# A change to a kernel

A Trainium2 kernel in raw Bass. Each change is traced through the code before it is run; then its result is given, and at the end why.

## The inputs

From the reference program:

~~~python
D_MODEL = 1024
BATCH = 1
SEQ = 256
DEPTH = 2
MEM_LEN = 256
HEAD_DIM = 64
N_SELF_HEADS = 12
N_KV_HEADS_SWA = 3
N_CROSS_HEADS = 4
SWA_WINDOW = 128
BLOCK = 128
ROPE_THETA = 10000.0
D_FF = 3584
N_EXPERTS = 8
TOP_K = 2
RMS_EPS = 1e-6
N_MIXERS = 2
MAX_START = 4096
SELF_W = N_SELF_HEADS * HEAD_DIM
KV_W_SWA = N_KV_HEADS_SWA * HEAD_DIM
CROSS_W = N_CROSS_HEADS * HEAD_DIM
IN_W_SWA = SELF_W + 2 * KV_W_SWA + CROSS_W
IN_W_SB = 3 * SELF_W + CROSS_W
MIX_W = SELF_W + CROSS_W
kernel_name = "hybrid_swa_stickbreak_memx_moe"
_drawn_inputs = setup_inputs
def setup_inputs(seed: int = 0) -> dict:
    key = jax.random.key(seed)
    ks = jax.random.split(key, 32)
    f32 = jnp.float32
    def nrm(k, shape, fan_in):
        return jax.random.normal(k, shape, f32) * (fan_in ** -0.5)
    def gain(k):
        return 1.0 + 0.05 * jax.random.normal(k, (D_MODEL,), f32)
    x = jax.random.normal(ks[0], (BATCH, SEQ, D_MODEL), f32)
    mem = jax.random.normal(ks[1], (BATCH, MEM_LEN, D_MODEL), f32)
    start = jax.random.randint(ks[2], (BATCH, 1), 0, MAX_START, dtype=jnp.int32)
    positions = start + jnp.arange(SEQ, dtype=jnp.int32)[None, :]
    return {
        "x": x,
        "mem": mem,
        "positions": positions,
        "l0_attn_pre_g": gain(ks[3]),
        "l0_mem_g": gain(ks[4]),
        "l0_w_in": nrm(ks[5], (D_MODEL, IN_W_SWA), D_MODEL),
        "l0_w_mem_kv": nrm(ks[6], (D_MODEL, 2 * CROSS_W), D_MODEL),
        "l0_sinks": 0.5 * jax.random.normal(ks[7], (N_SELF_HEADS,), f32),
        "l0_w_out": nrm(ks[8], (MIX_W, D_MODEL), MIX_W),
        "l0_attn_post_g": gain(ks[9]),
        "l0_ffn_pre_g": gain(ks[10]),
        "l0_w_gate": nrm(ks[11], (D_MODEL, D_FF), D_MODEL),
        "l0_w_up": nrm(ks[12], (D_MODEL, D_FF), D_MODEL),
        "l0_w_down": nrm(ks[13], (D_FF, D_MODEL), D_FF),
        "l0_ffn_post_g": gain(ks[14]),
        "l1_attn_pre_g": gain(ks[15]),
        "l1_mem_g": gain(ks[16]),
        "l1_w_in": nrm(ks[17], (D_MODEL, IN_W_SB), D_MODEL),
        "l1_w_mem_kv": nrm(ks[18], (D_MODEL, 2 * CROSS_W), D_MODEL),
        "l1_w_out": nrm(ks[19], (MIX_W, D_MODEL), MIX_W),
        "l1_attn_post_g": gain(ks[20]),
        "l1_ffn_pre_g": gain(ks[21]),
        "l1_w_router": nrm(ks[22], (D_MODEL, N_EXPERTS), D_MODEL),
        "l1_w_gate": nrm(ks[23], (N_EXPERTS, D_MODEL, D_FF), D_MODEL),
        "l1_w_up": nrm(ks[24], (N_EXPERTS, D_MODEL, D_FF), D_MODEL),
        "l1_w_down": nrm(ks[25], (N_EXPERTS, D_FF, D_MODEL), D_FF),
        "l1_ffn_post_g": gain(ks[26]),
    }
def setup_inputs(seed=0):
    import zlib
    import numpy as np
    out = dict(_drawn_inputs(seed))
    spreads = {}
    factors = {'l1_mem_g': 8.0}
    for name, (base, spread) in spreads.items():
        noise = np.random.default_rng([zlib.crc32(name.encode()), seed]).standard_normal(out[name].shape)
        drawn = base * np.exp(spread * noise) if base else spread * noise
        out[name] = __import__('jax').numpy.asarray(drawn.astype(out[name].dtype))
    for name, factor in factors.items():
        out[name] = (out[name] * factor).astype(out[name].dtype)
    return out
~~~

## The kernel

This version passes the check below. Parts that the changes do not touch are left out, as marked.

~~~python
from contextlib import ExitStack
import concourse.bass as bass
from concourse import mybir
P = 128
D = 1024
KD = D // P
S = 256
NT = S // P
HD = 64
NH = 12
NKV = 3
NC = 4
GQ = NH // NKV
MEM = 256
FF = 3584
FB = 512
NB = FF // FB
CB = FB // P
NE = 8
CAP = P
MAX_JOBS = NE + NE // 2 - 1
NJ = MAX_JOBS + 1
SLOTS = 2 * S
TABLED = 16 * 2 * NT
EPS = 1e-6
SCALE = HD ** -0.5
THETA = 10000.0
PW = KD * FB // 2
RAW = 6
CUT = 3
NPC = 6 * NB
NEG = -1.0e30
BIG = 3.0e38
TWO_PI = 6.283185307179586
# ... lines 35 to 37 left out
ROUND = 12582912.0
ALU = mybir.AluOpType
ACT = mybir.ActivationFunctionType
AX = mybir.AxisListType
# ... lines 42 to 46 left out
NORMS = ["l0_mem_g", "l0_attn_pre_g", "l0_attn_post_g", "l0_ffn_pre_g", "l1_mem_g", "l0_ffn_post_g",
         "l1_attn_pre_g", "l1_attn_post_g", "l1_ffn_pre_g", "l1_ffn_post_g"]
MEM0, PRE0, POST0, FPRE0, MEM1, FPOST0, PRE1, POST1, FPRE1, FPOST1 = range(len(NORMS))
NORM_ORDER = [(MEM0, 0), (MEM0, 1), (PRE0, 0), (PRE0, 1), (POST0, 0), (FPRE0, 0), (POST0, 1), (FPRE0, 1),
              (MEM1, 0), (MEM1, 1), (FPOST0, 0), (PRE1, 0), (FPOST0, 1), (PRE1, 1),
              (POST1, 0), (POST1, 1), (FPRE1, 0), (FPRE1, 1), (FPOST1, 0), (FPOST1, 1)]
NORM_COUNT = {x: n + 1 for n, x in enumerate(NORM_ORDER)}
NG = 2
PAIRS = (4, 5, 0, 1, 2, 3)
PAIR_COUNT = {p: n + 1 for n, p in enumerate(PAIRS)}
PAIR_BEFORE = {p: PAIRS[n - 2] for n, p in enumerate(PAIRS) if n >= 2}
MIX1 = (6, 4)
TURN = (1, 1, 4, 4, 4, 4, 0, 7)
USED_TURN = 27
class Banks:
    def __init__(self, filled, drained):
        self.filled, self.drained = filled, drained
        self.count = [0] * len(filled)
        self.at = {}
    def fill(self, label, bank, j=0):
        n = self.count[bank]
        self.count[bank] += 1
        self.at[label] = (bank, n + 1)
        return self.drained[bank], n + j * TURN[bank]
    def full(self, label, j=0):
        bank, n = self.at[label]
        return self.filled[bank], n + j * TURN[bank]
    def empty(self, label, j=0):
        bank, n = self.at[label]
        return self.drained[bank], n + j * TURN[bank]
    def full_sem(self, label):
        return self.filled[self.at[label][0]]
    def empty_sem(self, label):
        return self.drained[self.at[label][0]]
def trunk(nc, t):
    with ExitStack() as ctx:
        def sb(name, shape, dt=F32):
            return ctx.enter_context(nc.sbuf_tensor(name, shape, dt))
        def sem(name):
            return ctx.enter_context(nc.semaphore(name))
        raw = sb("raw", [P, RAW, PW])
        w_hi = sb("w_hi", [P, CUT, PW], F32R)
        w_lo = sb("w_lo", [P, CUT, PW], F32R)
        x_hi = sb("x_hi", [P, KD, S], F32R)
        x_lo = sb("x_lo", [P, KD, S], F32R)
        h_hi = sb("h_hi", [P, 2, FB], F32R)
        h_lo = sb("h_lo", [P, 2, FB], F32R)
        hres = sb("hres", [P, NT, D])
# ... lines 95 to 109 left out
        before = work[:, P:2 * P]
# ... lines 111 to 122 left out
        NU = 2 * (NKV + 1) * NT
# ... lines 124 to 160 left out
        psum = ctx.enter_context(nc.psum_tensor("psum", [P, 8, 512], F32))
# ... lines 162 to 186 left out
        zeros = w_lo[:, 0, 0:D].bitcast(F32)
        picked_hi, picked_lo = x_hi[:, :, 0:CAP], x_lo[:, :, 0:CAP]
        y_sb = work[:, 4096:5120]
        part0, part1 = xn, memb
        spare = reg_a[:, :].rearrange("p (t d) -> p t d", t=NT)
        xs = nc.dram_tensor("xs", (S, D), F32, kind="Internal").ap()
        ys = nc.dram_tensor("ys", (SLOTS + P, D), F32, kind="Internal").ap()
        table = nc.dram_tensor("table", (NJ * P, 4), I32, kind="Internal").ap()
        def unit(u, layer, i, tt):
            if layer == 0 and i < NKV:
                return u, layer, i, tt, qT, kT, (0, (tt + 1) * P), v, 0
            return u, layer, i, tt, qcT, kmT, (0, MEM), vm, 0
        UNITS0 = [unit(NT * i + tt, 0, i, tt) for i in range(NKV + 1) for tt in range(NT)]
        UNITS1 = [unit(len(UNITS0) + tt, 1, NKV, tt) for tt in range(NT)]
        def probsT(u):
            return (probsT0 if u < len(UNITS0) else probsT1)[:, u % 2]
        def bank(b, lo=0, hi=512):
            return psum[:, b, lo:hi]
        filled = [sem(f"bank{b}_filled") for b in range(8)]
        drained = [sem(f"bank{b}_drained") for b in range(8)]
        raw_full = [sem(f"raw{s}_full") for s in range(RAW)]
        hi_ok = sem("hi_ok")
        lo_ok = sem("lo_ok")
        used = sem("used")
        part_hi = sem("part_hi")
# ... lines 212 to 232 left out
        sp_step = sem("sp_step")
        bk = Banks(filled, drained)
        def cols(w, lo, hi):
            w = w.rearrange("(k p) n -> p k n", p=P)
            return [w[:, 4 * half:4 * half + 4, lo:hi] for half in range(2)]
        def down_rows(w, b):
            w = w[b * FB:(b + 1) * FB, :].rearrange("(p c) n -> p c n", c=CB)
            return [w[:, 2 * half:2 * half + 2, :] for half in range(2)]
# ... lines 241 to 247 left out
        def head_cols(w, g):
            w = w.rearrange("(k p) n -> p k n", p=P)
            return [w[:, :, r * NH * HD + g * 256:r * NH * HD + (g + 1) * 256] for r in range(2)]
# ... lines 251 to 269 left out
        PRE = len(loads)
# ... lines 271 to 274 left out
        def raw_at(n, c, w):
            return raw[:, n % RAW, 0:c * w].rearrange("p (c n) -> p c n", c=c)
        def cut_at(m, kind):
            c = 2 if kind == "d" else 4
            return [x[:, m % CUT, :].rearrange("p (c n) -> p c n", c=c) for x in (w_hi, w_lo)]
        block = ctx.enter_context(nc.Block())
        @block.tensor
        def _(pe):
            n_raw = [0]
            class Block:
                def __init__(self, w=FB):
                    self.n, self.w = n_raw[0], w
                    for n in (self.n, self.n + 1):
                        pe.wait_ge(raw_full[n % RAW], 16 * (n // RAW + 1))
                    n_raw[0] += 2
                def at(self, k, lo, hi):
                    return raw_at(self.n + k // 4, 4, self.w)[:, k % 4, lo:hi]
                def done(self, label):
                    free_after[self.n] = free_after[self.n + 1] = bk.full(label)
            def begin(label, b):
                s, n = bk.fill(label, b)
                if n > 0:
                    pe.wait_ge(s, n)
            def end(ins, label):
                ins.then_inc(bk.full_sem(label), 1)
            def turn(norm, tag, banks, tiles=range(NT), src=xn):
                for tt in tiles:
                    pe.wait_ge(scaled, NORM_COUNT[norm, tt])
                    for hf in range(2):
                        label = (tag, tt, hf)
                        begin(label, banks[2 * tt + hf])
                        for c in range(4):
                            k = 4 * hf + c
                            ins = pe.transpose(bank(banks[2 * tt + hf], c * P, (c + 1) * P),
                                               src[:, tt, k * P:(k + 1) * P], ident[:, :])
                        end(ins, label)
            def turned(tag, tt=None):
                for u in range(NT):
                    if tt in (None, u):
                        for hf in range(2):
                            pe.wait_ge(*bk.empty((tag, u, hf)))
            def memory_kv(layer, srcT, banks):
# ... lines 317 to 330 left out
                w.done(("vm", layer))
            def rows(label, b, srcT, tt, w, lo, hi, at=0, first=True, last=True):
                if first:
                    begin(label, b)
                for k in range(KD):
                    ins = pe.matmul(bank(b, at, at + hi - lo), srcT[:, k, tt * P:(tt + 1) * P],
                                    w.at(k, lo, hi), start=(k == 0), stop=(k == KD - 1))
                if last:
                    end(ins, label)
                return ins
            def turned_cols(label, b, w, los):
                begin(label, b)
                for i, lo in enumerate(los):
                    for k in range(KD):
                        ins = pe.matmul(bank(b, i * S, (i + 1) * S), w.at(k, lo, lo + P), xT[:, k, :],
                                        start=(k == 0), stop=(k == KD - 1))
                end(ins, label)
                return ins
            def scores(u, layer, i, tt, q, k, keys):
# ... lines 350 to 352 left out
                for s2 in range(2):
                    for b in range(2):
# ... lines 355 to 357 left out
                        ins = pe.matmul(bank(2 * (u % 2) + b, s2 * (hi - lo), (s2 + 1) * (hi - lo)), qc, kc,
                                        start=True, stop=True)
                        if s2 == 1:
                            end(ins, ("s", u, b))
            def turn_probs(u, nk):
                pe.wait_ge(norm_ok, u + 1)
                for b in range(2):
                    begin(("pT", u, b), 4 + b)
                    for s2 in range(2):
                        for kt in range(nk):
                            ins = pe.transpose(bank(4 + b, (s2 * 2 + kt) * P, (s2 * 2 + kt + 1) * P),
                                               probs[:, u % 2, b, s2, kt * P:(kt + 1) * P], ident[:, :])
                    end(ins, ("pT", u, b))
            def weigh(u, i, nk, val, kt0, bb=None):
# ... lines 372 to 375 left out
                for s2 in range(2):
                    for b in range(2):
                        h = (0 if i < NKV else 2 * s2 + b) * HD + (i * HD if i < NKV else 0)
                        for kt in range(nk):
                            ins = pe.matmul(psum[HD * b:HD * b + HD, bb, s2 * P:(s2 + 1) * P],
                                            val[:, kt0 + kt, h:h + HD], probsT(u)[:, b, s2, kt, :],
                                            start=(kt == 0), stop=(kt == nk - 1), skip_group_check=True)
                end(ins, ("o", u))
            def attend(units):
                for s in range(-1, len(units) + 2):
                    if s + 1 < len(units):
                        u, layer, i, tt, q, k, keys, val, kt0 = units[s + 1]
                        scores(u, layer, i, tt, q, k, keys)
                    if s >= 2:
                        u, i, keys, val, kt0 = (units[s - 2][x] for x in (0, 2, 6, 7, 8))
                        weigh(u, i, (keys[1] - keys[0]) // P, val, kt0)
                    if 1 <= s <= len(units):
                        u, keys = units[s - 1][0], units[s - 1][6]
                        turn_probs(u, (keys[1] - keys[0]) // P)
            def project_out(layer, last_unit_labels):
                for label in last_unit_labels:
                    pe.wait_ge(*bk.empty(label))
                ws = []
                for tt in range(NT):
                    for hf in range(2):
                        if tt == 0:
                            ws.append(Block())
                        rows(("mix", layer, tt, hf), 2 * tt + hf, mixT, tt, ws[hf], 0, FB)
                for hf in range(2):
                    ws[hf].done(("mix", layer, NT - 1, hf))
# ... lines 406 to 449 left out
            def thrice(out, x, w, first, last):
                pe.matmul(out, x[0], w[0], start=first, stop=False, skip_group_check=True)
                pe.matmul(out, x[0], w[1], start=False, stop=False, skip_group_check=True)
                return pe.matmul(out, x[1], w[0], start=False, stop=last, skip_group_check=True)
            rot = [0]
            n_used = [0]
            def gate_up(kind, b, tt):
# ... lines 457 to 459 left out
                for half in range(2):
# ... lines 461 to 463 left out
                    for c in range(4):
                        k = 4 * half + c
                        x = [y[:, k, tt * P:(tt + 1) * P] for y in (x_hi, x_lo)]
                        ins = thrice(bank(bk.at[label][0]), x, [y[:, c, :] for y in w], k == 0, k == KD - 1)
                    if half == 0 and tt == NT - 1:
                        ins.then_inc(used, 1)
                        n_used[0] += 1
                        cut_free[m] = (used, n_used[0])
                end(ins, label)
                if tt == NT - 1:
                    cut_free[m] = bk.full(label)
            def turn_hidden(b, tt):
                pe.wait_ge(*bk.empty(("u0", b, tt)))
                begin(("h0T", b, tt), 7)
                for c in range(CB):
                    ins = pe.transpose(bank(7, c * P, (c + 1) * P), hid0[:, b % 2, tt, c * P:(c + 1) * P],
                                       ident[:, :])
                end(ins, ("h0T", b, tt))
            def down(b, tt):
                if b == 0:
                    for hf in range(2):
                        begin(("y0", tt, hf), 2 * tt + hf)
                pe.wait_ge(*bk.empty(("h0T", b, tt)))
                for half in range(2):
                    m = place["d", b, half]
                    pe.wait_ge(lo_ok, m + 1)
                    w = cut_at(m, "d")
                    for hf in range(2):
                        for c in range(2):
                            cc = 2 * half + c
                            h = [y[:, tt, cc * P:(cc + 1) * P] for y in (h_hi, h_lo)]
                            ins = thrice(bank(2 * tt + hf), h, [y[:, c, hf * 512:(hf + 1) * 512] for y in w],
                                         b == 0 and cc == 0, b == NB - 1 and cc == CB - 1)
                        if b == NB - 1 and half == 1:
                            end(ins, ("y0", tt, hf))
                    if tt == NT - 1:
                        if b == NB - 1 and half == 1:
                            cut_free[m] = bk.full(("y0", tt, 1))
                        else:
                            ins.then_inc(used, 1)
                            n_used[0] += 1
                            cut_free[m] = (used, n_used[0])
            for b in range(NB):
                if b == 0:
                    turned("f0T", 0)
                gate_up("g", b, 0)
                if b == 0:
                    turn(FPRE0, "f0T", (4, 5, 6, 7), [1])
                    turned("f0T", 1)
                else:
                    turn_hidden(b - 1, 0)
                gate_up("g", b, 1)
                if b >= 1:
                    turn_hidden(b - 1, 1)
                gate_up("u", b, 0)
                gate_up("u", b, 1)
                if b >= 1:
                    down(b - 1, 0)
                    if b == NB - 1:
                        turn_hidden(b, 0)
                    down(b - 1, 1)
            turn_hidden(NB - 1, 1)
            turn(MEM1, "mem1T", (4, 5, 6, 4), src=memb)
            down(NB - 1, 0)
            down(NB - 1, 1)
            n_raw[0] = FFN0 + NPC
            turned("mem1T")
            w = Block()
            begin(("kmT", 1), 4)
            for c in range(2):
                for k in range(KD):
                    ins = pe.matmul(bank(4, c * S, (c + 1) * S), w.at(k, c * P, (c + 1) * P), memT[:, k, :],
                                    start=(k == 0), stop=(k == KD - 1))
            end(ins, ("kmT", 1))
            turn(PRE1, "x1T", (0, 1, 2, 3), [0])
            begin(("vm", 1), 5)
            for tt in range(NT):
                if tt == 1:
                    turn(PRE1, "x1T", (0, 1, 2, 3), [1])
                for k in range(KD):
                    ins = pe.matmul(bank(5, tt * 256, (tt + 1) * 256), memT[:, k, tt * P:(tt + 1) * P],
                                    w.at(k, 256, 512), start=(k == 0), stop=(k == KD - 1))
            end(ins, ("vm", 1))
            w.done(("vm", 1))
            turned("x1T")
            class HeadBlock:
                def __init__(self, label):
                    self.n, self.label = n_raw[0], label
                    pe.wait_ge(raw_full[self.n % RAW], 16 * (self.n // RAW + 1))
                    n_raw[0] += 1
                def at(self, k, lo, hi):
                    return raw_at(self.n, KD, 256)[:, k, lo:hi]
                def done(self):
                    free_after[self.n] = bk.full(self.label)
            def head_cols_in(kind, g, b):
                w = HeadBlock((kind, g))
                turned_cols((kind, g), b, w, (0, 128))
                w.done()
            def stick_scores(p):
                for b in range(2):
                    bb = 2 * (p % 2) + b
                    begin(("z", p, b), bb)
                    r = slice(HD * b, HD * b + HD)
                    pe.matmul(bank(bb, 0, 256), kT[r, p, 0:P], qT[r, p, :], start=True, stop=False,
                              skip_group_check=True)
                    ins = pe.matmul(bank(bb, 256, 384), kT[r, p, P:2 * P], qT[r, p, P:2 * P], start=False,
                                    stop=False, skip_group_check=True)
                    end(ins, ("z", p, b))
            def stick_sum(p):
                pe.wait_ge(soft_b, PAIR_COUNT[p])
                for b in range(2):
                    bb = 2 * (p % 2) + b
                    begin(("zc", p, b), bb)
                    pe.matmul(bank(bb, 0, 256), upper_neg[:, :], soft[:, p % 2, b, 0:256], start=False,
                              stop=False, skip_group_check=True)
                    pe.matmul(bank(bb, P, 2 * P), ones_neg[:, :], soft[:, p % 2, b, 256:384], start=False,
                              stop=False, skip_group_check=True)
                    ins = pe.matmul(bank(bb, 256, 384), upper_neg[:, :], soft[:, p % 2, b, 256:384],
                                    start=False, stop=True, skip_group_check=True)
                    end(ins, ("zc", p, b))
            def stick_weigh(p, bb):
                pe.wait_ge(stick_b, PAIR_COUNT[p])
                begin(("os", p), bb)
                for b in range(2):
                    h = (2 * p + b) * HD
                    o = psum[HD * b:HD * b + HD, bb, :]
                    pe.matmul(o[:, 0:256], v[:, 0, h:h + HD], stick[:, p % 2, b, 0:256], start=True,
                              stop=False, skip_group_check=True)
                    ins = pe.matmul(o[:, P:2 * P], v[:, 1, h:h + HD], stick[:, p % 2, b, 256:384],
                                    start=False, stop=True, skip_group_check=True)
                end(ins, ("os", p))
            def drained_all(*labels):
                for label in labels:
                    pe.wait_ge(*bk.empty(label))
            w = Block()
            for tt in range(NT):
                rows(("v1b", tt), 6 + tt, xT, tt, w, 0, 256)
            turned_cols(("qcT", 1), 4, w, (256, 384))
            w.done(("qcT", 1))
            drained_all(("qcT", 1), ("kmT", 1), ("vm", 1))
            for u, layer, g, tt, q, k, keys, val, kt0 in UNITS1:
                scores(u, layer, g, tt, q, k, keys)
            head_cols_in("q", 2, 6)
            head_cols_in("k", 2, 7)
            for u, layer, g, tt, q, k, keys, val, kt0 in UNITS1:
                turn_probs(u, MEM // P)
            drained_all(("q", 2), ("k", 2))
            stick_scores(4)
            stick_scores(5)
            w = Block()
            for tt in range(NT):
                rows(("v1a", tt), 6 + tt, xT, tt, w, 0, 512)
            w.done(("v1a", 1))
            for u, layer, g, tt, q, k, keys, val, kt0 in UNITS1:
                weigh(u, g, MEM // P, val, kt0, 4 + u % 2)
            stick_sum(4)
            stick_sum(5)
            head_cols_in("q", 0, 6)
            head_cols_in("k", 0, 7)
            drained_all(("v1b", 0), ("v1b", 1))
            stick_weigh(4, 4)
            stick_weigh(5, 5)
            drained_all(("q", 0), ("k", 0))
            stick_scores(0)
            stick_scores(1)
            head_cols_in("q", 1, 6)
            stick_sum(0)
            stick_sum(1)
            head_cols_in("k", 1, 7)
            drained_all(("v1a", 0), ("v1a", 1))
            stick_weigh(0, 4)
            stick_weigh(1, 5)
            drained_all(("q", 1), ("k", 1))
            stick_scores(2)
            stick_scores(3)
            early, late = (4, 5, 6, 7, 0, 1), (2, 3)
            wo = [Block(), Block()]
            def mix_part(tt, ks, last):
                for hf in range(2):
                    label = ("mix", 1, tt, hf)
                    b = MIX1[tt] + hf
                    if not last:
                        begin(label, b)
                    for k in ks:
                        ins = pe.matmul(bank(b), mixT[:, k, tt * P:(tt + 1) * P], wo[hf].at(k, 0, FB),
                                        start=(k == early[0]), stop=(k == late[-1]))
                    if last:
                        end(ins, label)
                        if tt == NT - 1:
                            wo[hf].done(label)
            drained_all(*[("o", u[0]) for u in UNITS1], ("os", 4), ("os", 5), ("os", 0), ("os", 1))
            mix_part(0, early, False)
            stick_sum(2)
            stick_sum(3)
            mix_part(1, early, False)
            stick_weigh(2, 0)
            stick_weigh(3, 1)
            drained_all(("os", 2), ("os", 3))
            mix_part(0, late, True)
            mix_part(1, late, True)
            pe.wait_ge(small_in, 16 * 3)
            begin(("logits",), 0)
            for tt in range(NT):
                turn(FPRE1, "f1T", (2, 3, 6, 7), [tt])
                turned("f1T", tt)
                for k in range(KD):
                    ins = pe.matmul(bank(0, tt * NE, (tt + 1) * NE), xT[:, k, tt * P:(tt + 1) * P],
                                    wr[:, k, :], start=(k == 0), stop=(k == KD - 1))
            end(ins, ("logits",))
            pe.wait_ge(chosen_ok, 1)
            begin(("rank",), 5)
            pe.matmul(bank(5, 0, NE), before_b[:, :], chosen_b[:, 0, :], start=True, stop=True)
            pe.matmul(bank(5, NE, 2 * NE), ones_b[:, :], chosen_b[:, 0, :], start=True, stop=False)
            pe.matmul(bank(5, NE, 2 * NE), before_b[:, :], chosen_b[:, 1, :], start=False, stop=True)
            pe.matmul(bank(5, 2 * NE, 3 * NE), ones_b[:, :], chosen_b[:, 0, :], start=True, stop=False)
            ins = pe.matmul(bank(5, 2 * NE, 3 * NE), ones_b[:, :], chosen_b[:, 1, :], start=False, stop=True)
            end(ins, ("rank",))
            def gather(labels, waits):
                for hf in range(2):
                    s, n = waits[hf]
                    pe.wait_ge(s, n)
                    for c in range(4):
                        k = 4 * hf + c
                        for tt in range(NT):
                            ins = pe.matmul(bank(4 + hf, c * P, (c + 1) * P), xn[:, tt, k * P:(k + 1) * P],
                                            pick[:, tt, :], start=(tt == 0), stop=(tt == NT - 1))
                    end(ins, labels[hf])
            pe.wait_ge(pick_ok, 1)
            gather([("pre-gather", 0), ("pre-gather", 1)],
                   [bk.fill(("pre-gather", hf), 4 + hf) for hf in range(2)])
            base = list(bk.count)
            used_before = n_used[0]
            pe.wait_ge(tables_ok, 1)
            n_jobs = pe.value_load(job_i[0:1, 3:4], min_val=NE, max_val=MAX_JOBS)
            for hf in range(2):
                pe.wait_ge(*bk.empty(("pre-gather", hf)))
            def expert_job(j, last):
                def jbegin(label, b):
                    pe.wait_ge(*bk.fill(label, b, j))
                def jcut(m, kind):
                    pe.wait_ge(lo_ok, NPC * j + (NPC + m + 1))
                    return cut_at(m, kind)
                def use(ins, m):
                    ins.then_inc(used, 1)
                    n_used[0] += 1
                    job_free[m] = n_used[0]
                def expert_rows(kind, b):
                    label = (kind, b)
                    bb = 2 + 2 * (b % 2) + (kind == "u")
                    jbegin(label, bb)
                    for half in range(2):
                        m = place[kind, b, half]
                        w = jcut(m, kind)
                        for c in range(4):
                            k = 4 * half + c
                            ins = thrice(bank(bb), (picked_hi[:, k, :], picked_lo[:, k, :]),
                                         [y[:, c, :] for y in w], k == 0, k == KD - 1)
                        if half == 0:
                            use(ins, m)
                    end(ins, label)
                    job_free[m] = label
                def expert_turn(b):
                    jbegin(("T", b), 7)
                    pe.wait_ge(*bk.empty(("u", b), j))
                    for c in range(CB):
                        ins = pe.transpose(bank(7, c * P, (c + 1) * P), hid1[:, b % 2, c * P:(c + 1) * P],
                                           ident[:, :])
                    end(ins, ("T", b))
                def expert_down(b, half):
                    if b == 0 and half == 0:
                        for hf in range(2):
                            jbegin(("y", hf), hf)
                    if half == 0:
                        pe.wait_ge(*bk.empty(("T", b), j))
                    m = place["d", b, half]
                    w = jcut(m, "d")
                    for hf in range(2):
                        for c in range(2):
                            cc = 2 * half + c
                            h = [y[:, b % 2, cc * P:(cc + 1) * P] for y in (h_hi, h_lo)]
                            ins = thrice(bank(hf), h, [y[:, c, hf * 512:(hf + 1) * 512] for y in w],
                                         b == 0 and cc == 0, b == NB - 1 and cc == CB - 1)
                        if b == NB - 1 and half == 1:
                            end(ins, ("y", hf))
                    if b == NB - 1 and half == 1:
                        job_free[m] = ("y", 1)
                    else:
                        use(ins, m)
                def next_rows():
                    pe.wait_ge(rows_in, 16 * j + 16)
                    for hf in range(2):
                        jbegin(("gather", hf), 4 + hf)
                        for c in range(4):
                            k = 4 * hf + c
                            ins = pe.transpose(bank(4 + hf, c * P, (c + 1) * P), x_rows[:, k * P:(k + 1) * P],
                                               ident[:, :])
                        end(ins, ("gather", hf))
                for b in range(NB):
                    expert_rows("g", b)
                    if last and b == 0:
                        pe.wait_ge(pick_last_ok, 1)
                        begin(("pickT",), 6)
                        for tt in range(NT):
                            ins = pe.transpose(bank(6, tt * P, (tt + 1) * P), pick_last[:, tt, :], ident[:, :])
                        end(ins, ("pickT",))
                    if b >= 1:
                        expert_turn(b - 1)
                    expert_rows("u", b)
                    if b >= 1:
                        expert_down(b - 1, 0)
                        if b == NB - 1:
                            expert_turn(b)
                            if not last:
                                next_rows()
                        expert_down(b - 1, 1)
                expert_down(NB - 1, 0)
                expert_down(NB - 1, 1)
                if not last:
                    for hf in range(2):
                        pe.wait_ge(*bk.empty(("gather", hf), j))
                    return
                pe.wait_ge(*bk.empty(("pickT",)))
                for hf in range(2):
                    pe.wait_ge(*bk.empty(("y", hf), j))
                for tt in range(NT):
                    for hf in range(2):
                        jbegin(("back", tt, hf), 2 + 2 * tt + hf)
                        ins = pe.matmul(bank(2 + 2 * tt + hf), pickT[:, tt, :], y_sb[:, hf * 512:(hf + 1) * 512],
                                        start=True, stop=True)
                        end(ins, ("back", tt, hf))
            with pe.Fori(0, n_jobs - 1) as j:
                expert_job(j, False)
            assert tuple(bk.count[b] - base[b] for b in range(8)) == TURN
            assert n_used[0] - used_before == USED_TURN
            bk.count = list(base)
            n_used[0] = used_before
            expert_job(n_jobs - 1, True)
        @block.scalar
        def _(act):
            links = [0]
            def link(ins):
                links[0] += 1
                ins.then_inc(act_chain, 1)
                act.wait_ge(act_chain, links[0])
            def copy(label, out, src, scale=None):
                act.wait_ge(*bk.full(label))
                act.activation(out, src, ACT.Copy, scale=1.0 if scale is None else scale)\
                    .then_inc(bk.empty_sem(label), 1)
            def square_sum(norm, tt, out, src):
                act.activation(out, src, ACT.Square, accum_out=ssq[:, norm, tt:tt + 1]).then_inc(summed, 1)
            def drain_turned(tag, dst, tiles=range(NT)):
                for tt in tiles:
                    label = (tag, tt, 0)
                    copy(label, dst[:, 0:4, tt * P:(tt + 1) * P],
                         bank(bk.at[label][0]).rearrange("p (c s) -> p c s", c=4))
            def exps(u, i, layer, nk):
                act.wait_ge(max_ok, u + 1)
                for b in range(2):
                    for s2 in range(2):
                        x = probs[:, u % 2, b, s2, 0:nk * P]
                        ins = act.activation(x, x, ACT.Exp, bias=nmax[:, u, 2 * s2 + b:2 * s2 + b + 1],
                                             accum_out=psum_e[:, u, 2 * s2 + b:2 * s2 + b + 1])
                if layer == 0 and i < NKV:
                    ins = act.activation(esink[:, u, :], esink[:, u, :], ACT.Exp)
                ins.then_inc(exp_ok, 1)
            def turned_probs(u, nk):
                copy(("pT", u, 0), probsT(u)[:, 0, :, 0:nk, :],
                     bank(4).rearrange("p (h k q) -> p h k q", h=2, k=2)[:, :, 0:nk, :])
            def mixed(u, i, tt):
                copy(("o", u), mixT[:, 2 * i:2 * i + 2, tt * P:(tt + 1) * P],
                     bank(bk.at["o", u][0], 0, 256).rearrange("p (c s) -> p c s", c=2))
            def attend(units):
                for s in range(len(units) + 2):
                    if s >= 2:
                        u, keys = units[s - 2][0], units[s - 2][6]
                        nk = (keys[1] - keys[0]) // P
                        turned_probs(u, nk)
                    if s < len(units):
                        u, layer, i, keys = (units[s][x] for x in (0, 1, 2, 6))
                        exps(u, i, layer, (keys[1] - keys[0]) // P)
                    if s >= 2:
                        mixed(*(units[s - 2][x] for x in (0, 2, 3)))
            def raise_part(label, out, src, j=0):
                act.wait_ge(*bk.full(label, j))
                act.activation(out, src, ACT.Copy).then_inc(part_hi, 1)
            def cut_high(m, n, round_no, free):
                act.wait_ge(raw_full[n % RAW], round_no)
                if free is not None:
                    act.wait_ge(*free)
                act.activation(w_hi[:, m % CUT, :], raw[:, n % RAW, :], ACT.Copy).then_inc(hi_ok, 1)
            def cut_high0(m):
                n = FFN0 + m
                cut_high(m, n, 16 * (n // RAW + 1), cut_free[m - CUT] if m >= CUT else None)
            for tt in range(NT):
                act.wait_ge(mem_in[tt], 16)
                square_sum(MEM0, tt, xn[:, tt, :], memb[:, tt, :])
            drain_turned("mem0T", memT)
            for tt in range(NT):
                act.wait_ge(x_in[tt], 16)
                act.wait_ge(*bk.full(("mem0T", tt, 1)))
                square_sum(PRE0, tt, xn[:, tt, :], hres[:, tt, :])
            copy(("kmT", 0), kmT, bank(6).rearrange("p (c s) -> p c s", c=2))
            copy(("vm", 0), vm, bank(7).rearrange("p (c s) -> p c s", c=2))
            drain_turned("x0T", xT)
            act.wait_ge(angles, 1)
            act.wait_ge(consts, 1)
            act.activation(rope_s[:, 2, :, :], rope_s[:, 0, :, :], ACT.Sin)
            act.activation(rope_s[:, 3, :, :], rope_s[:, 1, :, :], ACT.Sin, scale=-1.0,
                           bias=halfpi[:, 0:1]).then_inc(sines, 1)
            for tt in range(NT):
                copy(("vc", tt), v[:, tt, 64:192], bank(6 + tt, 0, 128))
            copy(("qcT", 0), qcT, bank(4).rearrange("p (c s) -> p c s", c=2))
            for tag in "ab":
                for tt in range(NT):
                    label = ("qT", tag, tt)
                    n = 4 if tag == "a" else 2
                    copy(label, qT[:, 0:4, tt * P:(tt + 1) * P] if tag == "a" else
                         qT[:, 4:6, tt * P:(tt + 1) * P],
                         bank(bk.at[label][0], 0, n * P).rearrange("p (c s) -> p c s", c=n))
            attend(UNITS0)
            def post_norm(norm, tt, labels, out):
                for hf in range(2):
                    act.wait_ge(*bk.full(labels + (tt, hf)))
                at = bk.at[labels + (tt, 0)][0]
                square_sum(norm, tt, out[:, tt, :], psum[:, at:at + 2, :].rearrange("p a b -> p (a b)"))
            def pre_norm(norm, tt, n_added):
                act.wait_ge(added, n_added + tt + 1)
                square_sum(norm, tt, xn[:, tt, :], hres[:, tt, :])
            def raise_f0(tt):
                for hf in range(2):
                    label = ("f0T", tt, hf)
                    raise_part(label, x_hi[:, 4 * hf:4 * hf + 4, tt * P:(tt + 1) * P],
                               bank(bk.at[label][0]).rearrange("p (c s) -> p c s", c=4))
            post_norm(POST0, 0, ("mix", 0), spare)
# ... lines 898 to 908 left out
            for i, (kind, b, half) in enumerate(pieces):
# ... lines 910 to 917 left out
                if (kind == "g" and b >= 1) or (kind, b) == ("d", NB - 2):
                    hb = b - 1 if kind == "g" else NB - 1
                    raise_part(("h0T", hb, tt), h_hi[:, tt, :], bank(7))
                if (kind, b, half) == ("d", NB - 1, 0):
                    drain_turned("mem1T", memT)
# ... lines 923 to 931 left out
            def queries(g):
                copy(("q", g), qT[:, 2 * g:2 * g + 2, :], bank(6).rearrange("p (c s) -> p c s", c=2), SCALE)
            def log_terms(p):
                for b in range(2):
                    act.wait_ge(*bk.full(("z", p, b)))
                x = soft[:, p % 2, :, :]
                if p in PAIR_BEFORE:
                    act.wait_ge(*bk.full(("zc", PAIR_BEFORE[p], 1)))
                link(act.activation(x, psum[:, 2 * (p % 2):2 * (p % 2) + 2, 0:384], ACT.Abs))
                link(act.activation(x, x, ACT.Exp, scale=-1.0))
                act.activation(x, x, ACT.Ln, bias=1.0).then_inc(soft_a, 1)
            def stick_exp(p):
                for b in range(2):
                    act.wait_ge(*bk.full(("zc", p, b)))
                if p in PAIR_BEFORE:
                    act.wait_ge(*bk.full(("os", PAIR_BEFORE[p])))
                for b in range(2):
                    ins = act.activation(stick[:, p % 2, b, :], bank(2 * (p % 2) + b, 0, 384), ACT.Exp)
                    ins.then_inc(bk.empty_sem(("zc", p, b)), 1)
            def stick_out(p):
                copy(("os", p), mixT[:, p, :], bank(bk.at["os", p][0], 0, 256))
# ... lines 953 to 982 left out
            def cut_high1(j, m):
                i = m - CUT
                free = None
                if i >= 0:
                    last = job_free[i]
                    free = bk.full(last, j) if isinstance(last, tuple) else (used, last + USED_TURN * j)
                cut_high(m, m, (16 * NPC // RAW) * j + 16 * (PRE // RAW + m // RAW + 1), free)
# ... lines 990 to 1000 left out
            def gathered(label, hf, j=0):
                raise_part(label, picked_hi[:, 4 * hf:4 * hf + 4, :],
                           bank(4 + hf).rearrange("p (k s) -> p k s", k=4), j)
# ... lines 1004 to 1007 left out
            def expert_job(j, last):
                def full(label):
                    act.wait_ge(*bk.full(label, j))
                for i, (kind, b, half) in enumerate(pieces):
                    if (kind, half) == ("g", 1):
# ... lines 1013 to 1015 left out
                        if b >= 1:
                            raise_part(("T", b - 1), h_hi[:, (b - 1) % 2, :], bank(7), j)
                    if (kind, b, half) == ("d", NB - 2, 0):
                        raise_part(("T", NB - 1), h_hi[:, (NB - 1) % 2, :], bank(7), j)
                    if last and (kind, b, half) == ("d", 0, 0):
                        copy(("pickT",), pickT, bank(6, 0, 256).rearrange("p (t s) -> p t s", t=NT))
# ... lines 1022 to 1032 left out
            with act.Fori(0, n_jobs - 1) as j:
                expert_job(j, False)
            expert_job(n_jobs - 1, True)
            for tt in range(NT):
                act.wait_ge(whole, NT + tt + 1)
                square_sum(FPOST1, tt, spare[:, tt, :], part0[:, tt, :])
        @block.vector
        def _(dve):
            links = [0]
            def link(ins):
                links[0] += 1
                ins.then_inc(dve_chain, 1)
                dve.wait_ge(dve_chain, links[0])
            def copy(label, out, src, scale=None):
                dve.wait_ge(*bk.full(label))
                ins = dve.tensor_copy(out, src) if scale is None else \
                    dve.tensor_scalar(out, src, scale, None, ALU.mult)
                ins.then_inc(bk.empty_sem(label), 1)
            def inverse_rms(norm, tt):
                dve.wait_ge(rstd_ok, NORM_COUNT[norm, tt])
            def gain_here(norm, tt):
                if tt == 0:
                    dve.wait_ge(gain_in[norm % NG], 16 * (norm // NG + 1))
            def scale_rows(norm, tt, out, src):
                gain_here(norm, tt)
                inverse_rms(norm, tt)
                ins = dve.scalar_tensor_tensor(out=out, in0=src, scalar=rstd[:, norm, tt:tt + 1],
                                               in1=gains[:, norm % NG, :], op0=ALU.mult, op1=ALU.mult)
                ins.then_inc(scaled, 1)
                dve.wait_ge(scaled, NORM_COUNT[norm, tt])
            def drain_turned(tag, dst, tiles=range(NT)):
                for tt in tiles:
                    label = (tag, tt, 1)
                    copy(label, dst[:, 4:8, tt * P:(tt + 1) * P],
                         bank(bk.at[label][0]).rearrange("p (c s) -> p c s", c=4))
            def add_normed(norm, tt, out, src):
                dve.tensor_tensor(out[:, tt, :], src, gains[:, norm % NG, :], ALU.mult).then_inc(scaled, 1)
                dve.wait_ge(scaled, NORM_COUNT[norm, tt])
                inverse_rms(norm, tt)
                dve.scalar_tensor_tensor(out=hres[:, tt, :], in0=out[:, tt, :], scalar=rstd[:, norm, tt:tt + 1],
                                         in1=hres[:, tt, :], op0=ALU.mult, op1=ALU.add).then_inc(added, 1)
            def post_norm(norm, tt, labels, out):
                at = bk.at[labels + (tt, 0)][0]
                gain_here(norm, tt)
                dve.wait_ge(summed, NORM_COUNT[norm, tt])
                add_normed(norm, tt, out, psum[:, at:at + 2, :].rearrange("p a b -> p (a b)"))
                for hf in range(2):
                    dve.sem_inc(bk.empty_sem(labels + (tt, hf)), 1)
            def pre_norm(norm, tt, src):
                scale_rows(norm, tt, xn[:, tt, :], src[:, tt, :])
            def row_max(u, layer, i, tt, nk):
# ... lines 1084 to 1088 left out
                K = nk * P
# ... lines 1090 to 1112 left out
            def normalise(u, layer, i, nk):
                dve.wait_ge(exp_ok, u + 1)
                if layer == 0 and i < NKV:
                    link(dve.tensor_tensor(psum_e[:, u, :], psum_e[:, u, :], esink[:, u, :], ALU.add))
                link(dve.reciprocal(recip[:, u, :], psum_e[:, u, :]))
                for b in range(2):
                    x = probs[:, u % 2, b, :, 0:nk * P]
                    ins = dve.tensor_tensor(x, x, recip[:, u, b:4:2].unsqueeze(2).to_broadcast((P, 2, nk * P)),
                                            ALU.mult)
                ins.then_inc(norm_ok, 1)
            def turned_probs(u, nk):
                copy(("pT", u, 1), probsT(u)[:, 1, :, 0:nk, :],
                     bank(5).rearrange("p (h k q) -> p h k q", h=2, k=2)[:, :, 0:nk, :])
            def attend(units):
                for s in range(len(units) + 2):
                    if s >= 2:
                        u, keys = units[s - 2][0], units[s - 2][6]
                        nk = (keys[1] - keys[0]) // P
                        turned_probs(u, nk)
                    if s < len(units):
                        u, layer, i, tt, keys = (units[s][x] for x in (0, 1, 2, 3, 6))
                        row_max(u, layer, i, tt, (keys[1] - keys[0]) // P)
                    if 1 <= s <= len(units):
                        u, layer, i, keys = (units[s - 1][x] for x in (0, 1, 2, 6))
                        normalise(u, layer, i, (keys[1] - keys[0]) // P)
            n_part = [0]
            def lower_part(label, out, src, high, j=None):
                n_part[0] += 1
                dve.wait_ge(part_hi, n_part[0] if j is None else n_part[0] + 9 * j)
                dve.tensor_tensor(out, src, high.bitcast(F32), ALU.subtract).then_inc(bk.empty_sem(label), 1)
            def cut_rest(m, n, count):
                dve.wait_ge(hi_ok, count)
                dve.tensor_tensor(w_lo[:, m % CUT, :], raw[:, n % RAW, :],
                                  w_hi[:, m % CUT, :].bitcast(F32), ALU.subtract).then_inc(lo_ok, 1)
# ... lines 1147 to 1205 left out
            def lower_f0(tt):
                for hf in range(2):
                    label = ("f0T", tt, hf)
                    part = (slice(None), slice(4 * hf, 4 * hf + 4), slice(tt * P, (tt + 1) * P))
                    lower_part(label, x_lo[part], bank(bk.at[label][0]).rearrange("p (c s) -> p c s", c=4),
                               x_hi[part])
            dve.wait_ge(cleared, 16 * (SLOTS // P))
            post_norm(POST0, 0, ("mix", 0), xn)
# ... lines 1214 to 1223 left out
            for i, (kind, b, half) in enumerate(pieces):
                tt = half
                if (kind == "g" and b >= 1) or (kind, b) == ("d", NB - 2):
                    hb = b - 1 if kind == "g" else NB - 1
                    lower_part(("h0T", hb, tt), h_lo[:, tt, :], bank(7), h_hi[:, tt, :])
                if (kind, b, half) == ("d", NB - 1, 0):
                    drain_turned("mem1T", memT)
# ... lines 1231 to 1246 left out
            def keys_in(g):
                copy(("k", g), kT[:, 2 * g:2 * g + 2, :], bank(7).rearrange("p (c s) -> p c s", c=2))
            def softplus(p):
                x = soft[:, p % 2, :, :]
                dve.wait_ge(soft_a, PAIR_COUNT[p])
                for b in range(2):
                    dve.scalar_tensor_tensor(out=x[:, b, :], in0=bank(2 * (p % 2) + b, 0, 384), scalar=0.0,
                                             in1=x[:, b, :], op0=ALU.max, op1=ALU.add)\
                        .then_inc(bk.empty_sem(("z", p, b)), 1)
                for b in range(2):
                    dve.wait_ge(*bk.empty(("z", p, b)))
                clear(x).then_inc(soft_b, 1)
            def clear(x):
                dve.tensor_tensor(x[:, :, 0:P], x[:, :, 0:P], clamp[:, :].unsqueeze(1).to_broadcast((P, 2, P)),
                                  ALU.min)
                return dve.tensor_tensor(x[:, :, 2 * P:3 * P], x[:, :, 2 * P:3 * P],
                                         clamp[:, :].unsqueeze(1).to_broadcast((P, 2, P)), ALU.min)
            def stick_clear(p):
                for b in range(2):
                    dve.wait_ge(*bk.empty(("zc", p, b)))
                clear(stick[:, p % 2, :, :]).then_inc(stick_b, 1)
# ... lines 1268 to 1342 left out
            def gathered(label, hf, j=None):
                part = (slice(None), slice(4 * hf, 4 * hf + 4), slice(None))
                lower_part(label, picked_lo[part], bank(4 + hf).rearrange("p (k s) -> p k s", k=4),
                           picked_hi[part], j)
# ... lines 1347 to 1383 left out
            def expert_job(j, last):
                def full(label):
                    dve.wait_ge(*bk.full(label, j))
                for i, (kind, b, half) in enumerate(pieces):
                    if (kind, half) == ("g", 1) and b >= 1:
                        lower_part(("T", b - 1), h_lo[:, (b - 1) % 2, :], bank(7), h_hi[:, (b - 1) % 2, :], j)
                    if (kind, half) == ("u", 1):
                        dve.wait_ge(*bk.empty(("g", b), j))
# ... lines 1392 to 1396 left out
                    if (kind, b, half) == ("d", NB - 2, 0):
                        lower_part(("T", NB - 1), h_lo[:, (NB - 1) % 2, :], bank(7), h_hi[:, (NB - 1) % 2, :], j)
                    if (kind, b, half) == ("d", NB - 2, 1) and not last:
                        for hf in range(2):
# ... lines 1401 to 1416 left out
            n_part[0] = parts_before
            expert_job(n_jobs - 1, True)
            for tt in range(NT):
                dve.wait_ge(whole, tt + 1)
# ... lines 1421 to 1432 left out
            def link(ins):
                links[0] += 1
                ins.then_inc(pool_chain, 1)
                pool.wait_ge(pool_chain, links[0])
            def load_gain(n):
                g = t[NORMS[n]].rearrange("(a d) -> a d", a=1).to_broadcast((P, D))
                pool.dma_start(gains[:, n % NG, :], g).then_inc(gain_in[n % NG], 16)
            for n in range(NG):
                load_gain(n)
            def where(m, lo, cmp, fill, step, ch):
                x = m[:, lo:lo + P]
                return pool.affine_select(out=x, in_=x, compare_op=cmp, fill=fill, base=0, pattern=[[step, P]],
                                          channel_multiplier=ch)
            def inverse_rms(norm, tt):
                x = rstd[:, norm, tt:tt + 1]
                pool.wait_ge(summed, NORM_COUNT[norm, tt])
                link(pool.tensor_scalar(x, ssq[:, norm, tt:tt + 1], 1.0 / D, EPS, ALU.mult, ALU.add))
                pool.tensor_tensor(x, x, mhalf[:, 0:1], ALU.pow).then_inc(rstd_ok, 1)
# ... lines 1451 to 1530 left out
            def load(n, src):
                _, c, w = src.shape
                sp.dma_start(raw_at(n, c, w), src).then_inc(raw_full[n % RAW], 16)
            def clear_rows():
                sp.wait_ge(zeros_ok, 1)
                for q in range(SLOTS // P):
                    sp.dma_start(ys[q * P:(q + 1) * P, :], zeros).then_inc(cleared, 16)
# ... lines 1538 to 1567 left out
            def cut_of(j, m):
                return lo_ok, NPC * j + (NPC + m - RAW + 1)
# ... lines 1570 to 1593 left out
_INS = ["x", "mem", "positions", "l0_attn_pre_g", "l0_mem_g", "l0_w_in", "l0_w_mem_kv", "l0_sinks", "l0_w_out",
# ... lines 1595 to 1597 left out
def kernel(**inputs):
# ... lines 1599 to 1603 left out
    for name in _INS:
        a = np.ascontiguousarray(inputs[name])
        arrays[f"in_{name}"] = a
        t[name] = nc.dram_tensor(f"in_{name}", a.shape, mybir.dt.from_np(a.dtype), kind="ExternalInput").ap()
    t["out"] = nc.dram_tensor("out", (1, S, D), F32, kind="ExternalOutput").ap()
# ... lines 1609 to 1612 left out
~~~

## The check

Each version is built for the chip and then run in the instruction-level simulator with its race detector on. The run must end, and the outputs must be finite and agree with the reference within bounds. A version can fail by a data race, a semaphore race, a deadlock, NaN or inf, wrong values, a read of memory that it has not written, or a refusal by the build. The simulator fills memory that was never written with NaN and refuses most reads of bytes that still belong to an earlier tile.

## Change 1, to the kernel above

~~~diff
--- before.py
+++ after.py
@@ -661,6 +661,12 @@
             drained_all(("os", 2), ("os", 3))
             mix_part(0, late, True)
             mix_part(1, late, True)
+            def keep_running(n):
+                pe.wait_ge(drained[1], bk.count[1])
+                for _ in range(n):
+                    pe.matmul(bank(1), x_hi[:, 0, 0:P], x_hi[:, 0:2, :].rearrange("p k s -> p (k s)"),
+                              start=True, stop=True, skip_group_check=True)
+            keep_running(28)
             pe.wait_ge(small_in, 16 * 3)
             begin(("logits",), 0)
             for tt in range(NT):
@@ -670,6 +676,7 @@
                     ins = pe.matmul(bank(0, tt * NE, (tt + 1) * NE), xT[:, k, tt * P:(tt + 1) * P],
                                     wr[:, k, :], start=(k == 0), stop=(k == KD - 1))
             end(ins, ("logits",))
+            keep_running(9)
             pe.wait_ge(chosen_ok, 1)
             begin(("rank",), 5)
             pe.matmul(bank(5, 0, NE), before_b[:, :], chosen_b[:, 0, :], start=True, stop=True)
@@ -688,9 +695,11 @@
                             ins = pe.matmul(bank(4 + hf, c * P, (c + 1) * P), xn[:, tt, k * P:(k + 1) * P],
                                             pick[:, tt, :], start=(tt == 0), stop=(tt == NT - 1))
                     end(ins, labels[hf])
+            keep_running(3)
             pe.wait_ge(pick_ok, 1)
             gather([("pre-gather", 0), ("pre-gather", 1)],
                    [bk.fill(("pre-gather", hf), 4 + hf) for hf in range(2)])
+            keep_running(6)
             base = list(bk.count)
             used_before = n_used[0]
             pe.wait_ge(tables_ok, 1)
~~~

### Trace

1. Hunks in order.
- Hunk 1 defines `keep_running(n)`: a wait on `drained[1]`, then n matmuls into `bank(1)` reading `x_hi[:, 0, 0:P]` and `x_hi[:, 0:2, :]`. It calls it with 28 before the `small_in` wait.
- Hunk 2 calls it with 9 after the logits end.
- Hunk 3 calls it with 3 before `pick_ok`, and with 6 after the pre-gather matmuls. No increment is added anywhere.

2. Shapes. The stationary operand is [128, 128] F32R. The moving operand has 2 × 256 = 512 columns, contiguous, F32R. The output `bank(1)` is [128, 512] fp32, one full 2 KiB bank. Both operands have the same dtype and start at partition 0. The Trainium skill's PSUM page allows 512 fp32 columns per matmul, so legality closes.

3. Could the new wait hang? `bk.count[1]` counts all fills of bank 1 so far. The last one is `stick_weigh(3, 1)`, label `("os", 3)`. `drained_all(("os", 2), ("os", 3))` already waits on `drained[1]` for exactly that fill number, since `empty` returns n for the latest fill. `mix_part` uses banks 6, 7, 4, 5. So the wait is the same value already met, and at all four calls the count is unchanged, since logits use bank 0, the turns 2, 3, 6, 7, rank 5 and gather 4, 5. No hang and no semaphore race.

4. Does anybody else touch bank 1 meanwhile? Its last reader is `stick_out(3)`, a copy out of bank 1 that increments `drained[1]` on completion, and it has been waited for. `post_norm` for POST1 reads banks 6-7 and 4-5 by `MIX1`. The next fill is `("y", 1)` in the first job, with start set on its first matmul. It is on the same engine, where matmuls run in program order, so the stale contents are overwritten. `base = list(bk.count)` and `TURN` are untouched. Bank 1 closes.

5. Were the bytes of `x_hi` written before the first call? `raise_f0` writes `x_hi[:, 4*hf:4*hf+4, tt*P:(tt+1)*P]` for both hf and tt, so k = 0, 1 and all 256 columns hold the dense layer's input. `lower_f0` reads them, and `gate_up` reads them as `y[:, k, tt*P:(tt+1)*P]`. So they are written and finite. Lines 162 to 186 are left out, so an alias of this buffer there is not judged.

6. Who writes `x_hi` next? `picked_hi, picked_lo = x_hi[:, :, 0:CAP], x_lo[:, :, 0:CAP]`. ScalarE's `gathered(label, hf)` calls `raise_part(label, picked_hi[:, 4*hf:4*hf+4, :], bank(4 + hf)...)`, which waits only on `bk.full(label, j)`. For hf = 0 this writes k 0..3, columns 0..127: exactly the bytes `x_hi[:, 0, 0:P]` and half of `x_hi[:, 0:2, :]`.

7. Are the first three calls safe against that write? The calls with 28, 9 and 3 stand before `gather(...)` on TensorE. The increment of `filled[4]` rides on the gather's last matmul for hf = 0. Matmuls complete in program order per the Trainium skill's TensorE page, so all 40 earlier reads are finished when ScalarE passes its wait. Closed.

8. Is the fourth call safe? On TensorE the order is gather hf = 0 (8 matmuls, increments `filled[4]`), gather hf = 1 (8 matmuls, increments `filled[5]`), then 6 dummies reading `x_hi`. ScalarE can write `picked_hi[:, 0:4, :]` from the first increment on, while the dummies are still ahead or running.

9. Could a left-out line order them? The calls of `gathered` for "pre-gather" are in left-out lines. Ordering the write after the dummies would need an increment by TensorE after them. TensorE's next instructions are waits and `value_load`, then `pe.wait_ge(*bk.empty(("pre-gather", hf)))`. The drain is incremented by `lower_part`, which waits for `part_hi`, which rides on the ScalarE write itself. So that write must happen before TensorE can increment anything further. Ordering the write before the dummies would need a wait by TensorE; the only wait is `drained[1]` at an old value, and `tables_ok` and the pre-gather drains are waited for after the dummies. Neither direction is ordered.

10. Effect on values: the dummies' result in bank 1 is never read, so the numbers would survive. The race detector still sees a ScalarE write and a TensorE read of the same SBUF bytes with no order.

11. Weighing: bank 1, the counts, shapes and initial contents close. The one fault is the `keep_running(6)` read of `x_hi` k 0 and 1 against ScalarE's first `picked_hi` write, unordered on every schedule. The forecast is a data race.

Verdict before the run: it fails with a data race (chance of passing: 4 in 100).

### Result

The version failed with a data race.

~~~text
RaceCondition: Single-core race (core 0)
WRITE(x_hi) without proper synchronization with prior op READ(x_hi) which is PE instruction #1854, but this WRITE is only synchronized with PE instructions through #1843.
Prior Instruction I-2354 :  PE Matmult out=[dt.float32@psum_set+512:[[4096, 128], [1, 512]]] in=[dt.float32r@x_hi_set:[[2048, 128], [1, 512]], dt.float32r@x_hi_set:[[2048, 128], [1, 128]]] start_tensor_calc=True stop_tensor_calc=True tile_size=(128, 128) tile_position=(0, 0) 
Current Instruction I-4397 : ACT Activation wait:S[bank4_filled]>=31 out=[dt.float32r@x_hi_set:[[2048, 128], [256, 4], [1, 128]]] in=[dt.float32@psum_set+2048:[[4096, 128], [1, 512]], 0, 1, 0] func=ActivationFunctionType.Copy  update:S[part_hi]++1
~~~

## Trying a fix

Steps 8 and 9 found this: the prior READ(x_hi), PE #1854, is a `keep_running(6)` matmul; I-4397 writes the same bytes after `bank4_filled` >= 31, which covers PE only through #1843. The dummies must follow both pre-gather drains, still before `tables_ok`.

~~~diff
--- before.py
+++ after.py
@@ -700,4 +700,6 @@
             gather([("pre-gather", 0), ("pre-gather", 1)],
                    [bk.fill(("pre-gather", hf), 4 + hf) for hf in range(2)])
+            for hf in range(2):
+                pe.wait_ge(*bk.empty(("pre-gather", hf)))
             keep_running(6)
             base = list(bk.count)
@@ -705,6 +707,4 @@
             pe.wait_ge(tables_ok, 1)
             n_jobs = pe.value_load(job_i[0:1, 3:4], min_val=NE, max_val=MAX_JOBS)
-            for hf in range(2):
-                pe.wait_ge(*bk.empty(("pre-gather", hf)))
             def expert_job(j, last):
                 def jbegin(label, b):
~~~

Each pre-gather drain comes from `lower_part`, which waits on `part_hi`, so the ScalarE writes precede the dummies. The next `picked_hi` write waits for a later TensorE fill. TensorE increments nothing between the old and new places of the waits, so moving them adds no deadlock, and no count changes. Left-out lines could still hide another writer of `x_hi`, but the experts read its picked half at this stage anyway. A pass is likely. Chance of passing: 93 in 100.

The patched version passed the check.

The run confirms that the waits in their new place end the race; it was not run on a chip. The patch cures the fault. It gives up the dummies' overlap with the two pre-gather drains. "must follow both pre-gather drains" is false: hf = 1 writes k 4..7, which no dummy reads, and other operands would do. "the same bytes" holds for k 0 and 1, columns 0..127. The VectorE `gathered` that calls `lower_part` is printed; its calls for "pre-gather", on which the forecast rests, stand in left-out lines.

## Why change 1 failed

A semaphore wait orders a write only behind the reads issued up to the increment it waits for. A read that TensorE issues later needs its own order with the write, even when its product is discarded.

Before the change, the experts' matmuls were the next TensorE reads of `x_hi` after the pre-gather, and they stood behind `pe.wait_ge(*bk.empty(("pre-gather", hf)))`.

On a chip the dummy might read mixed bytes, but its product in bank 1 is never read, and the first `("y", 1)` matmul starts with `start` set. By the code only the checker objects; this is not run on a chip.

The trace in hindsight. The forecast was right. Steps 6 to 9 decided it: the `picked_hi` alias, the increment on the hf = 0 gather, and six reads issued later. The count of 40 earlier dummies (28 + 9 + 3) and the 8 matmuls per gather half recount correctly.

Step 6 has a slip in "exactly the bytes": the write covers `x_hi[:, 0, 0:P]` and half of `x_hi[:, 0:2, :]`, but also k 2 and 3, which no dummy reads. The overlap is real, so the finding stands.

Step 9 has a slip in "the only wait is `drained[1]` at an old value". `gather` also executes `pe.wait_ge(s, n)` for hf = 1, on `drained[5]`. That value concerns the earlier `("rank",)` fill, so it does not order the ACT write either, and the finding stands.

Step 9 noted that the pre-gather calls of `gathered` are left out. The message settles that doubt for the ACT write. The patched version uses the direction that step 9 named, a TensorE wait in front of the dummies.

To carry over. When dummy matmuls are added to keep TensorE busy, look up every alias of the operand they read, and check each write to those bytes against each dummy, even if the product is discarded: either the dummy stands behind a wait that covers the write, or the write waits, directly or through other engines, for an increment that covers that dummy, such as one that rides on it or on a TensorE matmul, transpose or drain issued after it. A write may fall between two groups of dummies, as here between the first three calls and the fourth.
